# A change to a kernel

A Trainium2 kernel in raw Bass. Each change is traced through the code before it is run; then its result is given, and at the end why.

## The inputs

From the reference program:

~~~python
D_MODEL = 1024
BATCH = 1
SEQ = 512
DEPTH = 2
HEAD_DIM = 64
N_Q_HEADS = 8
N_KV_HEADS = 2
GQA_GROUP = N_Q_HEADS // N_KV_HEADS
WINDOW = 128
ROPE_THETA = 10000.0
RET_HEADS = 4
RET_QK_DIM = 128
RET_V_DIM = 2 * RET_QK_DIM
RET_CHUNK = 128
RET_THETA = 10000.0
D_FF = 4 * D_MODEL
EPS = 1e-6
ATT_Q = N_Q_HEADS * HEAD_DIM
ATT_KV = N_KV_HEADS * HEAD_DIM
RET_QK = RET_HEADS * RET_QK_DIM
RET_V = RET_HEADS * RET_V_DIM
SPLIT_SIZES = (ATT_Q, ATT_KV, ATT_KV, RET_QK, RET_QK, RET_V, RET_V, D_MODEL, D_MODEL)
W_IN = sum(SPLIT_SIZES)
SPLIT_POINTS = tuple(int(v) for v in np.cumsum(SPLIT_SIZES)[:-1])
CHUNK = 64
Q_BLOCK = 128
ATT_HEADS = 8
ATT_HEAD_DIM = 64
IDX_HEADS = 8
IDX_DIM = 64
TOPK_MAX = 256
ROPE_THETA_2 = 500000.0
ROPE_FRACTION_DIV = 4
GLA_HEADS = 4
GLA_DK = 128
GLA_DV = 256
GLA_GATE_RANK = 16
GLA_TAU = 16.0
D_FF_2 = 2816
CONV_WIDTH = 3
LN_EPS = 1e-5
DN_ALPHA = (2.0 * DEPTH) ** 0.25
DN_BETA = (8.0 * DEPTH) ** -0.25
IDXQ_WIDTH = IDX_HEADS * IDX_DIM
def setup_inputs(seed=0):
    out = dict(first_inputs(seed))
    for name, value in second_inputs(seed + 1).items():
        if name != "x":
            out[name + "_2"] = value
    return out
def setup_inputs(seed=0):
    import zlib
    import numpy as np
    out = dict(_drawn_inputs(seed))
    spreads = {}
    factors = {'sinks': 6.766,
     'gla_b_gate_2': 4.4,
     'gla_norm_g_2': 8.0,
     'b_mix_out_2': 2.699,
     'conv_b_2': 6.002}
    for name, (base, spread) in spreads.items():
        noise = np.random.default_rng([zlib.crc32(name.encode()), seed]).standard_normal(out[name].shape)
        drawn = base * np.exp(spread * noise) if base else spread * noise
        out[name] = __import__('jax').numpy.asarray(drawn.astype(out[name].dtype))
    for name, factor in factors.items():
        out[name] = (out[name] * factor).astype(out[name].dtype)
    return out
~~~

## The kernel

This version passes the check below. Parts that the changes do not touch are left out, as marked.

~~~python
from contextlib import ExitStack
import numpy as np
import concourse.bass as bass
from concourse import mybir
F32 = mybir.dt.float32
F32R = mybir.dt.float32r
I32 = mybir.dt.int32
ALU = mybir.AluOpType
ACT = mybir.ActivationFunctionType
AX = mybir.AxisListType.X
P = 128
D = 1024
S = 512
DEPTH = 2
KD = D // P
NB = S // P
EPS = 1e-6
LN_EPS = 1e-5
NEG = -1.0e30
TAKEN = -3.0e38
PANEL = 2048
HD = 64
WINDOW = 128
RET_HEADS, RET_QK, RET_V = 4, 128, 256
D_FF = 4 * D
FF1_GROUPS = 8
TOPK = min(256, S // 4)
GLA_HEADS, GLA_DK, GLA_DV, GLA_RANK, GLA_TAU = 4, 128, 256, 16, 16.0
D_FF2 = 2816
FF2_GROUPS = D_FF2 // (2 * P)
DN_ALPHA = (2.0 * DEPTH) ** 0.25
ROPE_ORDER = np.r_[0:16, 32:48, 16:32, 48:64]
NPA = 33 + 4 * FF1_GROUPS
# ... lines 34 to 39 stand in the diff
def _cols(w, n=256):
    return [_panel(w[:, c:c + n]) for c in range(0, w.shape[1], n)]
def _stream(i):
    out = []
    for l in range(DEPTH):
        w = i["w_in"][l]
        q, k, v, rq, rk, rv, rg, ga, gb = np.split(w, [512, 640, 768, 1280, 1792, 2816, 3840, 4864], axis=1)
        q = q.reshape(D, 2, 4, HD).transpose(0, 2, 1, 3)[..., ROPE_ORDER].reshape(D, 512)
        k = k.reshape(D, 2, HD)[..., ROPE_ORDER].reshape(D, 128)
        wa = i["w_a"][l].reshape(2, 4, HD, D).transpose(1, 0, 2, 3).reshape(512, D)
        qp = _cols(q)
        out += [qp[0], _panel(np.concatenate([k, v], 1)), qp[1]] + _cols(rq) + _cols(rk) + _cols(ga)
        rvp, rgp = _cols(rv), _cols(rg)
        out += [rvp[0]] + _cols(wa, 512) + [rgp[0]]
        for h in range(1, RET_HEADS):
            out += [rvp[h], rgp[h]]
        out += _cols(gb) + _cols(i["w_b"][l]) + _cols(i["w_out"][l])
        up = _cols(i["w_up"][l])
        down = [p for g in range(FF1_GROUPS) for p in _cols(i["w_down"][l][g * 512:(g + 1) * 512], 512)]
        out += up[0:2]
        for g in range(FF1_GROUPS):
            out += up[2 * g + 2:2 * g + 4] + down[2 * g:2 * g + 2]
    for l in range(DEPTH):
        w = i["w_in_2"][l]
        aq, ak, av, iq, ik, iw, gq, gk, gv, glr, gr, ga, gb = np.split(
            w, [512, 1024, 1536, 2048, 2112, 2120, 2632, 3144, 4168, 4184, 5208, 6232], axis=1)
        z = np.zeros((D, 1), np.float32)
        misc = _panel(np.concatenate([ik, glr, np.repeat(z, 16, 1), iw, np.repeat(z, 24, 1)], axis=1))
        out += _cols(iq) + [np.concatenate([misc, np.zeros((P, PANEL // 2), np.float32)], axis=1)] + _cols(aq) + _cols(ak) + _cols(av) + _cols(ga)
        gkp = _cols(gk)
# ... lines 70 to 88 left out
VA = dict(g_mix=0, g_mlp=8, sinks=16)
VB = dict(gla_g=0, b_mix=8, ln1_g=16, ln1_b=24, ln2_g=32, ln2_b=40, conv_b=48, conv_w=92, g_final=224)
VW = 232
def _vectors(i):
    out = np.zeros((2 * DEPTH, P, VW), np.float32)
    for l in range(DEPTH):
        a, b = out[l], out[DEPTH + l]
# ... lines 96 to 106 left out
CA = dict(ident=0, ones=128, decay=512, xi=1024, zeta=1536, mask=1540)
CB = dict(ident=0, ones=128, later=384, total=512, inv=514)
# ... lines 109 to 147 left out
class Steps:
    def __init__(self, eng, name, sem, marks, sems):
        self.eng, self.name, self.sem, self.marks, self.sems = eng, name, sem, marks, sems
        self.n = 0
    def after(self, *names, own=True):
        need = {}
        for name in names:
            if name is None or (name not in self.marks and not self.marks.get("complete")):
                continue
            who, n = self.marks[name]
            need[who] = max(need.get(who, 0), n)
        if own:
            need[self.name] = self.n
        for who, n in need.items():
            if n > 0:
                self.eng.wait_ge(self.sems[who], n)
    def done(self, instruction, *name):
        instruction.then_inc(self.sem, 1)
        self.n += 1
        if name:
            self.marks[name if len(name) > 1 else name[0]] = (self.name, self.n)
def program(nc, stream, x_in, consts_in, rot_in, vec_in, wgate_in, pos_in, out, marks):
    ctx = ExitStack()
    with ctx:
        def sb(name, shape, dt=F32):
            return ctx.enter_context(nc.sbuf_tensor(name, shape, dt))
        def sem(name):
            return ctx.enter_context(nc.semaphore(name))
        X = sb("x", [P, KD, S])
        XH, XL = sb("x_hi", [P, KD, S], F32R), sb("x_lo", [P, KD, S], F32R)
        with nc.sbuf_tensor("scratch", [P, 2 * KD, S], F32) as scratch:
            YSCR = scratch
        YH, YL = sb("y_hi", [P, KD, S], F32R), sb("y_lo", [P, KD, S], F32R)
        WH, WL = sb("w_hi", [P, 2, PANEL], F32R), sb("w_lo", [P, 2, PANEL], F32R)
        RAW = sb("w_raw", [P, 2, PANEL])
        with nc.sbuf_tensor("arena", [P, 28, S], F32) as arena:
            AR = arena
        sb("arena_lower", [P, 12, S])
        OWN_H, OWN_L = {}, {}
        for p in range(2):
            OWN_H[p], OWN_L[p] = sb("own_hi%d" % p, [P, PANEL], F32R), sb("own_lo%d" % p, [P, PANEL], F32R)
        TMP = sb("tmp", [P, 4, S])
        CT = sb("ct", [P, CW])
        ROT = sb("rotary", [P, 2, S])
        VEC = sb("vec", [P, 2, VW])
        ST = sb("stats", [P, 108])
        WG = sb("w_gate", [P, S])
        PS = ctx.enter_context(nc.psum_tensor("ps", [P, 8, S], F32))
        raw_full = [sem("raw_full0"), sem("raw_full1")]
        hi_ready, lo_ready = sem("hi_ready"), sem("lo_ready")
# ... lines 198 to 204 stand in the diff
        conv_begun, tap_added, gelu_done = sem("conv_begun"), sem("tap_added"), sem("gelu_done")
        block = ctx.enter_context(nc.Block())
        def unit(a, n=1):
            return AR[:, a:a + n, :]
        G = unit(20, 8)
        SB = unit(0, 8)
        n_consts = [0]
        def const_dma(eng, dst, src, name):
            if n_consts[0]:
                eng.wait_ge(const_loaded, 16 * n_consts[0])
            eng.dma_start(dst, src).then_inc(const_loaded, 16)
            n_consts[0] += 1
            marks[name] = ("const", 16 * n_consts[0])
        def at_a(l):
            n = NPA * l
            return dict(q=n, kv=n + 1, rq=n + 3, rk=n + 5, ga=n + 7, rv0=n + 11, wa=n + 12, rv=n + 13, gb=n + 21, wb=n + 25,
                        wo=n + 29, ff=n + 33)
        def at_b(l):
            n = DEPTH * NPA + NPB * l
            return dict(iq=n, misc=n + 2, q=n + 3, k=n + 5, v=n + 7, ga=n + 9, gq=n + 13, gk=n + 15, wa=n + 17,
                        gv=n + 19, gb=n + 27, wb=n + 31, wo=n + 35, ff=n + 39)
        own_place = {at(l)["ff"] + p: p for at in (at_a, at_b) for l in range(DEPTH) for p in range(2)}
        own_place.update({at_b(l)["ff"] + 3 * FF2_GROUPS - 2 + p: p for l in range(DEPTH) for p in range(2)})
        own_place.update({at_b(l)["iq" if l == 0 else "misc"] + p: p for l in range(DEPTH) for p in range(2)})
        def columns_used(c):
            return PANEL // 2 if c == at_b(1)["misc"] else PANEL
        def high(c):
            return OWN_H[own_place[c]] if c in own_place else WH[:, c % 2, :]
        def low(c):
            return OWN_L[own_place[c]] if c in own_place else WL[:, c % 2, :]
        @block.sync
        def _(sp):
            for c in range(4):
                k = slice(2 * c, 2 * c + 2)
                sp.dma_start(X[:, k, :], x_in.rearrange("(k p) s -> p k s", p=P)[:, k, :]).then_inc(x_loaded[c], 16)
                marks[("x_in", c)] = ("x%d" % c, 16)
            sp.wait_ge(x_loaded[2], 16)
            with sp.Fori(0, NPANELS // 2) as i:
                for s in range(2):
                    sp.wait_ge(lo_ready, 2 * i + s + 1)
                    sp.dma_start(RAW[:, s, :], stream[bass.ds(2 * i + s, 1), :, :].rearrange("o p n -> p (o n)"))\
                        .then_inc(raw_full[s], 16)
            for k in range(KD):
                sp.wait_ge(sems["act"], marks.get(("b", DEPTH - 1, "ln2_x", k), ("act", 1))[1])
                sp.dma_start(out.rearrange("(k p) s -> p k s", p=P)[:, k, :], X[:, k, :]).then_inc(stored, 16)
            sp.wait_ge(stored, 16 * KD)
        @block.gpsimd
        def _(pool):
            pool.sem_inc(lo_ready, 2)
            def low_half(first, i, j):
                c = first + j
                for o in range(0, columns_used(c), S):
                    if o % (2 * S) == 0:
                        pool.wait_ge(hi_ready, 4 * i + 2 * c + o // (2 * S) + 1)
                    ins = nc.gpsimd.tensor_tensor(low(c)[:, o:o + S], RAW[:, c % 2, o:o + S], high(c)[:, o:o + S].bitcast(F32),
                                                  ALU.subtract)
                ins.then_inc(lo_ready, 1)
            first = 0
            for end in sorted(c for c, p in own_place.items() if p == 0) + [NPANELS]:
                if end > first:
                    with pool.Fori(0, (end - first) // 2) as i:
                        low_half(first, i, 0)
                        low_half(first, i, 1)
# ... lines 268 to 273 stand in the diff
            g1, g2 = FF1_GROUPS * DEPTH, FF2_GROUPS * l
            return 4 * (g1 + g2), 8 * (g1 + g2), 4 * g1 + 2 * g2
        def tiles_b(i):
            return ((8, 9), (10, 11), (12,), (0, 1), (2, 3), (4, 5), (6, 7))[i]
        def columns_b(j):
            return slice(P, S) if 8 <= j < 12 else slice(0, S)
        def dots_behind(j):
            return ((), (), (0, 1), (2, 3), (4, 5), (6, 7), (8, 9), (10, 11))[j]
        def mask_b(b):
            if b == 3:
                return YSCR[:, KD, :]
            o = 18 * S + (0, 128, 384)[b]
            return AR[:, :, :].rearrange("p a s -> p (a s)")[:, o:o + (b + 1) * P]
        def pairs_a(l):
            out = []
            for i in range(16):
                n, j = i // 4, i % 4
                k0, nk = max(n - 1, 0), min(n + 1, 2)
                out.append(dict(nk=nk * P, part=n, q=AR[:, j, n * P:(n + 1) * P], k=AR[:, 4, k0 * P:(k0 + nk) * P],
                                v=lambda kb, k0=k0: AR[:, 5, (k0 + kb) * P:(k0 + kb + 1) * P],
                                mask=CT[:, 1796 - nk * P:1796], sink=2 * j,
                                ready=[("a", l, "v_read"), ("a", l, "roped", 4)],
                                o=lambda m, n=n, j=j: AR[:, 14 + j:14 + j + m, n * P:(n + 1) * P]))
            return out
        def pairs_b(l):
            out = []
            for i in range(16):
                b, j = i // 4, i % 4
                out.append(dict(nk=(b + 1) * P, part=b, q=AR[:, j, b * P:(b + 1) * P], k=AR[:, 4 + j, 0:(b + 1) * P],
                                v=lambda kb, j=j: AR[:, 14 + kb, 2 * j * 64:(2 * j + 2) * 64],
# ... lines 304 to 307 left out
        def dots_kept(i, nk):
            return TMP[:, 2 * (i % 2):2 * (i % 2) + 2, 0:nk]
        def probs(i, nk):
            return YSCR[:, KD + 2:KD + 4, 0:nk] if i % 3 == 2 else TMP[:, 2 * (i % 3):2 * (i % 3) + 2, 0:nk]
# ... lines 312 to 335 left out
        def next_rot(l, t):
            return {("a", DEPTH - 1): 0}.get((t, l), l + 1 if t == "b" and l + 1 < DEPTH else None)
# ... lines 338 to 341 left out
        def bank_of(*name):
            return PS[:, marks.get(("bank",) + name, 0), :]
# ... lines 344 to 360 left out
        def _(pe):
            T = Steps(pe, "pe", sems["pe"], marks, sems)
# ... lines 363 to 420 left out
            def gemm_two(n, banks, ready, high_ready, name, columns):
                for p in range(2):
                    pe.wait_ge(lo_ready, n + p + 3)
                for j, b in enumerate(banks):
# ... lines 425 to 427 left out
                for k in range(KD):
                    T.after(high_ready(k), own=False)
                    for j, b in enumerate(banks):
# ... lines 431 to 433 left out
                    for j, b in enumerate(banks):
# ... lines 435 to 489 left out
            def offset_sum(t, l, which, bank, ready):
                T.after(ready, bank_reader[bank], own=False)
                mm = pe.matmul(PS[:, bank, :], CT[:, 128:256], X[:, 0, :], start=True, stop=True)
                T.done(mm, t, l, which + "_c")
                bank_reader[bank] = (t, l, which + "_shifted", KD - 1)
            def layer_sums(t, l, which, bank):
# ... lines 496 to 501 left out
                token_columns(TMP[:, 1, :], bank + 3, P, False, False)
                T.after((t, l, which + "_sum"), bank_reader[bank + 1], own=False)
                T.done(token_columns(TMP[:, 2, :], bank + 1, OWN_COLUMNS), t, l, which + "_tokens")
                T.after((t, l, which + "_sq", KD - 1), own=False)
                T.done(token_columns(square_of(which, KD - 1), bank + 3, P, False), t, l, which + "_ms")
                spread(bank + 2, (t, l, which + "_minus_mean"), (t, l, which + "_mean"), 0)
                bank_reader[bank + 1] = (t, l, which + "_token_ms")
                bank_reader[bank + 2] = (t, l, which + "_centered", KD - 1)
# ... lines 510 to 519 left out
            def inverse_deviation(bank, t, l, which):
                T.after((t, l, which + "_acc", KD - 2), bank_reader[bank], own=False)
                token_columns(TMP[:, 2, :], bank, P, True, False)
                T.after((t, l, which + "_sq", KD - 1), own=False)
                T.done(token_columns(TMP[:, (KD - 1) % 2, :], bank, P, False), t, l, which + "_ms")
# ... lines 525 to 529 left out
            def attention(pairs, l, t, fillers):
# ... lines 531 to 533 left out
                def scores(i):
                    nk = steps[i][0]["nk"]
                    for u, U in enumerate(steps[i]):
# ... lines 537 to 549 left out
                def outputs(i):
                    n = steps[i][0]["nk"] // P
                    T.after((t, l, "pt_read", i), (t, l, "o_read", i - 1) if i else bank_reader[2], own=False)
                    for u, U in enumerate(steps[i]):
# ... lines 554 to 585 left out
            def mixer_gemms(l, w, t, gates):
                ring[0] = 4
                for i, _ in enumerate(gates):
# ... lines 589 to 606 left out
            def ffn(l, t, ff, groups, kt, base_t, base_d, base_h, h_ready, behind_panel=None, behind_tile=None):
# ... lines 608 to 610 left out
                def first_up():
# ... lines 612 to 623 left out
                    offset_sum(t, l, "ln2", 4, (t, l, "x2_scaled", 0))
# ... lines 625 to 744 left out
            for l in range(DEPTH):
# ... lines 746 to 788 left out
                for h in range(RET_HEADS):
# ... lines 790 to 804 left out
                    for c in range(NB - 1):
                        mm = pe.matmul(PS[:, 6 + c // 2, (c % 2) * 256:(c % 2) * 256 + 256], TMP[:, 1, c * P:(c + 1) * P],
# ... lines 807 to 810 left out
                    for e in range(2):
                        for c in range(NB):
                            ps = PS[:, 4 + e, c * P:(c + 1) * P]
                            mm = pe.matmul(ps, v[:, c, e * P:(e + 1) * P], TMP[:, 0, c * P:(c + 1) * P],
                                           start=True, stop=(c == 0))
                            if c:
                                o = 4 * S + (c - 1) * 256 + e * P
                                mm = pe.matmul(ps, AR[:, o // S, o % S:o % S + P], TMP[:, 2, c * P:(c + 1) * P],
# ... lines 819 to 826 left out
                def sums_of_squares():
                    token_sums(TMP[:, 2, :], 6, (t, l, "n2_acc", KD - 1), (t, l, "n2_ms"))
# ... lines 829 to 834 left out
            for l in range(DEPTH):
# ... lines 836 to 919 left out
                def variance(h):
                    column_sums(lambda e: TMP[:, 0, :], 1, 3, lambda e: (t, l, "o_sq_sum", h),
# ... lines 922 to 961 left out
                for which in ("ln1", "ln2"):
                    if which == "ln2":
# ... lines 964 to 966 left out
                    if (which, l) != ("ln2", DEPTH - 1):
                        keep_clock(bank + 1, 2)
        @block.scalar
        def _(act):
            A = Steps(act, "act", sems["act"], marks, sems)
            def hi(c, k=0, i=0, used=None):
# ... lines 973 to 981 left out
                for o in range(0, columns_used(c), 2 * S):
                    act.activation(wh[:, o:o + 2 * S], RAW[:, s, o:o + 2 * S], ACT.Copy)\
                       .then_inc(hi_ready, PANEL // columns_used(c))
            def panel_used(c):
                who, n = marks.get(("panel", c), ("pe", 1))
                return sems[who], n
# ... lines 988 to 991 left out
            def read(name, dst, func=ACT.Copy, *after, **kw):
                A.after(name, *after)
                A.done(act.activation(dst, bank_of(*name), func, **kw), *(("read",) + name))
            def split_hi(dst, src, after, name, own=True):
                A.after(*after, own=own)
                A.done(act.activation(dst, src, ACT.Copy), *name)
# ... lines 998 to 1002 left out
            def norm_squares(t, l, which, x_ready):
                return squares(lambda k: X[:, k, :], KD, lambda k: TMP[:, k % 2, :], x_ready,
                               lambda k: (t, l, which + "_acc", max(k - 2, 1)) if k >= 2 else None, (t, l, which + "_sq"))
            def root(sums, n, eps, name, after):
                A.after(*after)
                e = 96 if eps == EPS else 97
                A.done(act.activation(TMP[:, 3, :], sums, ACT.Sqrt, scale=1.0 / n, bias=ST[:, e:e + 1]), *name)
            def attention(pairs, l, t, fillers):
# ... lines 1011 to 1028 left out
                def read_transposes(i):
                    w = len(steps[i]) * steps[i][0]["nk"]
                    A.after((t, l, "pt", i), (t, l, "o", i - 2) if i >= 2 else None)
                    A.done(act.activation(probs_t(i, w), PS[:, 6:8, 0:w], ACT.Copy), t, l, "pt_read", i)
                def read_outputs(i):
                    n = len(steps[i])
                    A.after((t, l, "o", i))
                    A.done(act.activation(steps[i][0]["o"](n), PS[:, 2, 0:n * P].rearrange("p (u s) -> p u s", u=n), ACT.Copy),
# ... lines 1037 to 1067 left out
            def mixer_gemms(l, w, t, gates, squared=iter(())):
# ... lines 1069 to 1082 left out
                for p in range(4):
                    if p > 1:
                        hi(w["wb"] + p + 1)
                    if t == "b" and p == 0:
                        for k in range(KD):
                            A.after()
                            A.done(act.activation(X[:, k, :], X[:, k, :], ACT.Identity, scale=DN_ALPHA,
# ... lines 1090 to 1104 left out
            def ffn(l, t, ff, groups, kt, base_t, base_d, base_h):
                per = 2 + (2 if kt == 4 else 1)
                base_c = base_d - 8 * FF1_GROUPS * DEPTH if kt == 2 else 0
# ... lines 1108 to 1131 left out
                def up(gc, gi, i):
# ... lines 1133 to 1135 left out
                    final = kt == 2 and gi == 0 and gc == groups - 1
                    for p in range(2):
# ... lines 1138 to 1140 left out
                        elif final:
# ... lines 1142 to 1150 left out
                        for m in range(2):
                            j = 2 * p + m
                            if kt == 2:
# ... lines 1154 to 1163 left out
                                if final and j == 2:
# ... lines 1165 to 1170 left out
                        if kt == 4:
                            for m in range(2):
# ... lines 1173 to 1176 left out
                                act.activation(YH[:, 4 * buf + j, :], AR[:, 4 + j, :], ACT.Copy).then_inc(hid_hi, 1)
                    if kt == 2:
                        act.wait_ge(hid_ready, base_h + 2 * g + 2)
                        if not (gi == 0 and gc == 0) and not final:
                            next_panel(gc - 1, gi, i)
                        for m in range(2):
                            if not (gi == 0 and gc < 2):
                                act.wait_ge(down_full, CREDIT + base_d + 8 * (g - 1))
                            act.activation(YH[:, 2 * buf + m, :], AR[:, 6 + m, :], ACT.Copy).then_inc(hid_hi, 1)
# ... lines 1186 to 1224 left out
            def norm(t, l, which, squared, bank, second_panel, to_x=False):
# ... lines 1226 to 1234 left out
                for k in range(KD):
                    if to_x and k == 4:
                        hi(second_panel + 1, used=panel_used(second_panel - 3))
                    src = X[:, k, :] if to_x else TMP[:, k % 2, :]
# ... lines 1239 to 1242 left out
            for l in range(DEPTH):
# ... lines 1244 to 1260 left out
                A.done(act.activation(AR[:, 5, :], PS[:, 6, :], ACT.Copy), t, l, "v_read")
# ... lines 1262 to 1287 left out
                def rv_reads(h):
                    hi(w["rv"] + 2 * h + 1)
                    for m in range(2):
                        read((t, l, "rv", h, m), values_a(h)[:, m, :], ACT.Copy, (t, l, "ao_lo", 3),
# ... lines 1292 to 1306 left out
                for h in range(RET_HEADS + 1):
                    run(reads)
                    if h < RET_HEADS:
                        A.after((t, l, "rkt", h), (t, l, "kv", h - 1) if h else (t, l, "pt"))
                        z = CA["zeta"] + h
                        A.done(act.activation(TMP[:, 1, :], PS[:, 5, :], ACT.Copy, scale=CT[:, z:z + 1]), t, l, "kz", h)
# ... lines 1313 to 1320 left out
                    if h < RET_HEADS:
# ... lines 1322 to 1325 left out
                        for e in range(2):
                            A.after((t, l, "r_lo", 2 * h - 1) if h else None)
                            A.done(act.activation(AR[:, 18 + e, :], PS[:, 4 + e, :], ACT.Copy), t, l, "r_copied", h, e)
# ... lines 1329 to 1331 left out
                def stream_hi(k):
                    A.after(("read", t, l, "wo", k), (t, l, "merged_read", k))
                    g = VA["g_mlp"] + k
                    A.done(act.activation(XH[:, k, :], X[:, k, :], ACT.Copy, scale=VEC[:, l % 2, g:g + 1]), t, l, "h2_hi", k)
# ... lines 1336 to 1345 left out
                A.done(act.activation(TMP[:, 2, :], PS[:, 7, :], ACT.Copy), t, l, "n2_spread_read")
# ... lines 1347 to 1349 left out
            norm("f", 0, "n1", norm_squares("f", 0, "n1", lambda k: ("a", DEPTH - 1, "ffn_out", k)), 4,
                 at_b(0)["misc"], to_x=True)
            const_dma(act, VEC[:, 1, :], vec_in[3], "vec3")
            for l in range(DEPTH):
# ... lines 1354 to 1360 left out
                for i in range(7):
                    if i > 2:
                        hi(w["iq"] + i + 1, used=panel_used(w["iq"] + i - 3) if l and i < 5 else None)
                    for j in tiles_b(i):
                        if j == 12:
                            A.after((t, l, "q", j))
                            A.done(act.activation(AR[:, 18, :], bank_of(t, l, "q", j), ACT.Copy), t, l, "small_copied")
                            A.done(act.activation(AR[64:128, j, :], bank_of(t, l, "q", j)[0:64, :], ACT.Copy))
                            A.done(act.activation(AR[0:64, j, :], bank_of(t, l, "q", j)[0:64, :], ACT.Copy),
                                   "read", t, l, "q", j)
                        else:
                            c = columns_b(j)
                            A.after((t, l, "q", j))
                            A.done(act.activation(AR[:, j, c], bank_of(t, l, "q", j)[:, c], ACT.Copy), "read", t, l, "q", j)
# ... lines 1375 to 1377 left out
                def tok_read(name, p, m):
                    u0 = (14 if name == "av" else 4) + 2 * m
                    A.after((t, l, name, p, m))
                    A.done(act.activation(AR[:, u0:u0 + 2, p * 256:(p + 1) * 256],
                                          bank_of(t, l, name, p, m).rearrange("p (a b) -> p a b", a=2), ACT.Copy),
# ... lines 1383 to 1413 left out
                for n in range(NB):
                    A.after((t, l, "gate", n))
                    A.done(act.activation(TMP[:, n, :], PS[:, 4 + n, :], ACT.Abs), t, l, "gate_abs", n)
                for n in range(NB):
                    A.after((t, l, "gate_abs", n), own=False)
                    A.done(act.activation(TMP[:, n, :], TMP[:, n, :], ACT.Exp, scale=-1.0), t, l, "gate_exp", n)
                for n in range(NB):
                    A.after((t, l, "gate_exp", n), own=False)
                    A.done(act.activation(TMP[:, n, :], TMP[:, n, :], ACT.Ln, bias=1.0), t, l, "soft", n)
                hi(w["gv"])
                def decay_read(n):
                    A.after((t, l, "decay", n), (t, l, "la", 3))
                    A.done(act.activation(TMP[:, n, :], PS[:, decay_bank(n), :], ACT.Exp), t, l, "decay_read", n)
# ... lines 1427 to 1435 left out
                def gv_reads(h):
                    hi(w["gv"] + max(2 * h, 1))
                    for m in range(2):
                        A.after((t, l, "gv_mean", h, m), (t, l, "g_out", h - 2, 7) if h >= 2 else None)
                        for c in range(2):
                            e, mean = slice(256 * c, 256 * c + 256), 4 * (h % 2) + 2 * m + c
                            A.done(act.activation(AR[:, 14 + 2 * (h % 2) + m, e], bank_of(t, l, "gv", h, m)[:, e],
                                                  ACT.Identity, bias=ST[:, mean:mean + 1]), "read", t, l, "gv", h, m)
# ... lines 1444 to 1455 left out
                def gla_squares(h):
                    for e in range(2):
                        A.after((t, l, "o_copied", h, e), (t, l, "kd", 3), (t, l, "o_ms", h - 1) if h else None)
                        A.done(act.activation(TMP[:, e, :], AR[:, 18 + e, :], ACT.Square), t, l, "o_sq", h, e)
# ... lines 1460 to 1470 left out
                for h in range(GLA_HEADS + 1):
                    if h:
                        gla_squares(h - 1)
                    run(reads)
                    if h:
                        root(PS[:, 3, :], GLA_DV, LN_EPS, (t, l, "o_ms_read", h - 1), [(t, l, "o_ms", h - 1), "eps"])
                    run(reads)
                    if h:
                        gla_hi(h - 1)
                    run(reads)
                    if h < GLA_HEADS:
                        for e in range(2):
                            A.after((t, l, "g_out", h, 7), (t, l, "r_lo", 2 * h - 1) if h else None)
                            A.done(act.activation(AR[:, 18 + e, :], PS[:, 6 + e, :], ACT.Copy, scale=GLA_DK ** -0.5),
                                   t, l, "o_copied", h, e)
                        marks[(t, l, "o_out_read", h)] = ("act", A.n)
                        if h + 1 < GLA_HEADS:
                            run(reads)
                def layer_squares(which):
                    return squares(lambda k: X[:, k, :], KD, lambda k: square_of(which, k),
                                   lambda k: ("read", t, l, "wo", k) if which == "ln1" else (t, l, "ffn_out", k),
                                   lambda k: None, (t, l, which + "_sq"))
                squaring = layer_squares("ln1")
                mixer_gemms(l, w, t, gates, squaring)
                for which, gain in (("ln1", VB["ln1_g"]), ("ln2", VB["ln2_g"])):
                    if which == "ln2":
                        if l + 1 < DEPTH:
                            hi(at_b(l + 1)["iq"] + 1)
                        warm_root()
                        squaring = layer_squares("ln2")
                    for _ in squaring:
                        pass
# ... lines 1503 to 1508 stand in the diff
                            b = VEC[:, l % 2, gain + k + 8:gain + k + 9]
                            A.after((t, l, which + "_scaled", k), own=False)
                            A.done(act.activation(XH[:, k, :], X[:, k, :], ACT.Identity, bias=b), t, l, which + "_hi", k)
                            if which == "ln2":
                                marks[(t, l + 1, "x_hi", k)] = ("act", A.n)
                        j = k - 2
                        if j >= 0:
                            b = VEC[:, l % 2, gain + j + 8:gain + j + 9]
                            A.after((t, l, which + "_scaled", j), (t, l, which + "_split", j) if split else None, own=False)
                            if which == "ln1":
                                A.after((t, l, "ln1_b"), own=False)
                                A.done(act.activation(X[:, j, :], X[:, j, :], ACT.Identity, scale=DN_ALPHA,
                                                      bias=ST[:, 8 + j:9 + j]), t, l, "x2_scaled", j)
                            else:
                                A.done(act.activation(X[:, j, :], X[:, j, :], ACT.Identity, bias=b), t, l, "ln2_x", j)
                        if which == "ln2" and l + 1 < DEPTH and k in (3, KD + 1):
                            hi(at_b(l + 1)["misc"] + (0 if k == 3 else 1))
                        if (which, k) == ("ln1", 3):
                            hi(w["ff"] + 2, used=panel_used(w["wo"] + 2))
                        if (which, k) == ("ln1", KD + 1):
                            hi(w["ff"] + 3, used=panel_used(w["wo"] + 3))
                    if which == "ln1":
                        ffn(l, t, w["ff"], FF2_GROUPS, 2, *bases(t, l))
        @block.vector
        def _(dve):
            V = Steps(dve, "dve", sems["dve"], marks, sems)
            dve.sem_inc(down_added, CREDIT)
            V.done(dve.memset(ST[:, 96:97], EPS))
            V.done(dve.memset(ST[:, 97:98], LN_EPS), "eps")
# ... lines 1538 to 1540 left out
            def rope(x, swap, name, after, part=TMP[:, 2, :], columns=slice(0, S)):
# ... lines 1542 to 1548 left out
                V.done(dve.tensor_tensor(x, x, part, ALU.add), *name)
            def inverse_root(after):
                V.after(*after)
                V.done(dve.reciprocal(TMP[:, 3, :], TMP[:, 3, :]))
            def sums(src, ready, name):
                for k in range(1, KD if name[2] == "n2_acc" else KD - 1):
                    a = src(0) if k == 1 else TMP[:, 2, :]
                    V.after(ready(0) if k == 1 else None, ready(k))
                    V.done(dve.tensor_tensor(TMP[:, 2, :], a, src(k), ALU.add), *name, k)
                    yield
            def square_sums(t, l, which):
                return sums(lambda k: TMP[:, k % 2, :], lambda k: (t, l, which + "_sq", k), (t, l, which + "_acc"))
            def shift(t, l, which, k):
                V.after((t, l, which + "_c"), (t, l, "x_scaled" if which == "ln1" else "x2_scaled", k), own=False)
                V.done(dve.scalar_tensor_tensor(X[:, k, :], PS[:, 4, :], -1.0 / P, X[:, k, :], ALU.mult, ALU.add),
                       t, l, which + "_shifted", k)
            def layer_tile(t, l, which, m):
                added = {2: (1,), 3: (2,), 4: (3,), 5: (4,), 6: (5,)} if which == "ln1" else {3: (1,), 4: (2,), 5: (3,), 6: (4,)}
                if m:
                    V.after()
                    V.done(dve.tensor_tensor(TMP[:, 2, :], X[:, 0, :] if m == 1 else TMP[:, 2, :], X[:, m, :], ALU.add),
                           t, l, which + "_sum")
                for k in added.get(m, ()):
                    V.after((t, l, which + "_sq", k - 1), (t, l, which + "_sq", k))
                    V.done(dve.tensor_tensor(TMP[:, 1, :], square_of(which, 0) if k == 1 else TMP[:, 1, :],
                                             square_of(which, k), ALU.add), t, l, which + "_sq_sum")
# ... lines 1575 to 1577 left out
            def norm(t, l, which, gain, to_x=False):
# ... lines 1579 to 1581 left out
                def dst(k):
                    return X[:, k, :] if to_x else TMP[:, k % 2, :]
# ... lines 1584 to 1588 left out
                for k in range(KD + 1):
                    if k < KD:
                        V.after(*[hi_name(k - 2), lo_name(k - 2)] if k >= 2 else [(t, l, which + "_spread")], own=False)
                        V.done(dve.scalar_tensor_tensor(dst(k), X[:, k, :], gains[:, k:k + 1], PS[:, spread_bank, :],
# ... lines 1593 to 1596 left out
            def attention(pairs, l, t, beside):
                steps = steps_of(pairs, t)
                last = len(steps) - 1
                def maxima(i):
# ... lines 1601 to 1604 left out
                    for u, U in enumerate(steps[i]):
                        for v in range(2):
# ... lines 1607 to 1609 left out
                            V.done(dve.tensor_tensor_reduce(pr[:, v, e], U["mask"], PS[:, 4 + v, e], -(HD ** -0.5), least,
                                                            ALU.add, ALU.min, ST[:, c + 4 + h:c + 5 + h]), t, l, "s_read", i)
# ... lines 1612 to 1616 left out
                def normalise(i):
# ... lines 1618 to 1621 left out
                    if steps[i][0]["sink"] is not None:
                        V.done(dve.tensor_tensor(sums, sums, ST[:, c + 12:c + 12 + 2 * n], ALU.add))
# ... lines 1624 to 1653 left out
            def angles(l):
# ... lines 1655 to 1660 left out
                V.done(dve.tensor_scalar(turns, angle, 1.0 / (2 * np.pi), 12582912.0, ALU.mult, ALU.add))
                V.after()
                V.done(dve.tensor_scalar(turns, turns, 12582912.0, None, ALU.subtract))
                for part in (6.28125, 2 * np.pi - 6.28125):
                    V.after()
                    V.done(dve.scalar_tensor_tensor(angle, turns, -part, angle, ALU.mult, ALU.add))
                V.after()
                V.done(dve.tensor_scalar(angle, angle, -3.1415925, 3.1415925, ALU.max, ALU.min), "b", l, "angle")
            def rot_tables(l):
# ... lines 1670 to 1674 left out
                V.done(dve.tensor_scalar(ROT[:, 0, :], AR[:, 12, :], -2.0, 1.0, ALU.mult, ALU.add), "b", l, "rot_tables")
            def mixer_gemms(l, t):
# ... lines 1677 to 1679 left out
                for m in range(8):
# ... lines 1681 to 1684 left out
                    V.done(dve.tensor_tensor(G[:, m, :], G[:, m, :], SB[:, m, :], ALU.add), t, l, "merged", m)
# ... lines 1686 to 1689 left out
                def stream_lo(k):
                    g = VA["g_mlp"] + k
                    V.after((t, l, "h2_hi", k), own=False)
                    V.done(dve.scalar_tensor_tensor(XL[:, k, :], X[:, k, :], VEC[:, l % 2, g:g + 1],
# ... lines 1694 to 1698 left out
                for m in range(8):
                    V.after((t, l, "wo", m))
                    V.done(dve.tensor_tensor(X[:, m, :], X[:, m, :], bank_of(t, l, "wo", m), ALU.add), "read", t, l, "wo", m)
# ... lines 1702 to 1713 left out
            def ffn(l, t, groups, kt, base_t, base_d, base_h, adding):
                base_c = (base_d - 8 * FF1_GROUPS * DEPTH) // 2 if kt == 2 else 0
                V.after()
                if kt == 2:
                    for k in range(KD):
                        shift(t, l, "ln2", k)
                    V.after()
                def up(gc, gi, i):
# ... lines 1722 to 1724 left out
                    for p in range(2):
                        if kt == 2:
                            for m in range(2):
                                j = 2 * p + m
                                ch = 2 * g + m + (2 * FF2_GROUPS if p else 0)
                                for tap in (1, 2):
# ... lines 1731 to 1736 left out
                                    ins = dve.scalar_tensor_tensor(AR[:, j, tap:S], PS[:, j, 0:n], wv, AR[:, j, tap:S],
                                                                   ALU.mult, ALU.add)
                                    ins.then_inc(tap_added if tap == 1 else up_read, 1)
                        if kt == 4:
                            for m in range(2):
# ... lines 1742 to 1747 left out
                                dve.scalar_tensor_tensor(AR[:, j, :], PS[:, j, :], 0.0, TMP[:, 2, :], ALU.max, ALU.mult)\
# ... lines 1749 to 1769 left out
                def down(gc, gi, i):
                    g = gc + gi * i
                    for m in range(8):
                        dve.wait_ge(down_full, CREDIT + base_d + 8 * g + m + 1)
                        dve.wait_ge(down_added, CREDIT + base_d + 8 * g + m - 7)
                        dve.tensor_tensor(X[:, m, :], X[:, m, :], PS[:, 4 + m % 4, :], ALU.add).then_inc(down_added, 1)
# ... lines 1776 to 1780 left out
                def down_pair(g):
                    for m in range(8):
                        dve.wait_ge(down_full, CREDIT + base_d + 8 * g + 2 * m + 2)
                        dve.wait_ge(down_added, CREDIT + base_d + 8 * g + m - 7)
                        dve.tensor_tensor(X[:, m, :], X[:, m, :], PS[:, 4 + m % 4, :], ALU.add).then_inc(down_added, 2)
                        dve.wait_ge(down_added, CREDIT + base_d + 8 * g + 2 * m + 2)
                        layer_tile(t, l, "ln2", m)
# ... lines 1788 to 1804 left out
            for l in range(DEPTH):
                t = "a"
                for b in range(4):
                    marks[(t, l, "mask", b)] = marks.get("consts_a", ("const", 16))
# ... lines 1809 to 1828 left out
                for h in range(RET_HEADS + 1):
                    if h:
                        V.after((t, l, "r_sq", h - 1, 0), (t, l, "r_sq", h - 1, 1))
                        V.done(dve.tensor_tensor(AR[:, 2, :], AR[:, 2, :], AR[:, 3, :], ALU.add), t, l, "r_sq_sum", h - 1)
                    if h < RET_HEADS:
                        dec, xi = CA["decay"] + h * P, CA["xi"] + h * P
                        V.after((t, l, "rs", h), (t, l, "r_out", h - 1, 1) if h else (t, l, "pt"))
                        V.done(dve.tensor_tensor(chunks(TMP[:, 0, :]), chunks(PS[:, 4, :]), per_chunk(dec), ALU.mult),
                               t, l, "rs_decayed", h)
                        V.after()
                        V.done(dve.tensor_tensor(chunks(TMP[:, 2, :]), chunks(AR[:, 6 + h, :]), per_chunk(xi), ALU.mult),
                               t, l, "qx", h)
                    if h:
                        inverse_root([(t, l, "r_ms_read", h - 1)])
                        for e in range(2):
                            V.after((t, l, "r_copied", h - 1, e))
                            V.done(dve.tensor_tensor(AR[:, 18 + e, :], AR[:, 18 + e, :], TMP[:, 3, :], ALU.mult))
# ... lines 1846 to 1848 left out
                    if h < RET_HEADS:
# ... lines 1850 to 1853 left out
                        for c in (1, 2):
                            ps = PS[:, 6, 256:512] if c == 1 else PS[:, 7, 0:256]
                            V.after()
                            V.done(dve.scalar_tensor_tensor(flat[:, 256 * c:256 * c + 256], flat[:, 256 * c - 256:256 * c],
                                                            g_chunk, ps, ALU.mult, ALU.add), t, l, "state", h, c + 1)
# ... lines 1859 to 1864 left out
                ffn(l, t, FF1_GROUPS, 4, *bases(t, l), square_sums(*(("a", l + 1) if l + 1 < DEPTH else ("f", 0)), "n1"))
            norm("f", 0, "n1", VB["g_final"], to_x=True)
            for l in range(DEPTH):
# ... lines 1868 to 1889 left out
                def weigh(i):
                    b = 1 + i // 4
                    sc = mask_b(b)
                    for u in (2 * i, 2 * i + 1):
# ... lines 1894 to 1899 left out
                        else:
                            V.done(dve.scalar_tensor_tensor(sc, src, wcol, sc, ALU.mult, ALU.add), t, l, "acc", u)
# ... lines 1902 to 1925 left out
                for n in range(NB):
                    V.after((t, l, "soft", n), (t, l, "ao_hi", 3))
                    V.done(dve.scalar_tensor_tensor(AR[:, 8 + n, :], PS[:, 4 + n, :], 0.0, TMP[:, n, :],
                                                    ALU.min, ALU.subtract), t, l, "la", n)
                branch_gate(l, t)
                for n in range(NB):
                    V.after((t, l, "decay_read", n), *[("read", t, l, "gk", p, n // 2) for p in range(2)])
                    V.done(dve.tensor_tensor(AR[:, 4 + n, :], AR[:, 4 + n, :], TMP[:, n, :], ALU.mult), t, l, "kd", n)
                def state(h, c):
# ... lines 1935 to 1940 left out
                    else:
                        V.done(dve.scalar_tensor_tensor(new, old, ST[:, 64 + 8 * h + c:65 + 8 * h + c], ps,
                                                        ALU.mult, ALU.add), t, l, "state", h, c)
                def value_mean(h, m):
                    mean = ST[:, 4 * (h % 2) + 2 * m:4 * (h % 2) + 2 * m + 2]
                    V.after((t, l, "gv", h, m), ("read", t, l, "gv", h - 2, m) if h >= 2 else None)
                    V.done(dve.tensor_reduce(mean, bank_of(t, l, "gv", h, m).rearrange("p (c e) -> p c e", c=2), AX, ALU.add))
                    V.after()
                    V.done(dve.tensor_scalar(mean, mean, -1.0 / GLA_DV, None, ALU.mult), t, l, "gv_mean", h, m)
                def gate(h):
                    for e in range(2):
                        g = VB["gla_g"] + 2 * h + e
                        V.after((t, l, "o_sq", h, e))
                        V.done(dve.scalar_tensor_tensor(AR[:, 18 + e, :], AR[:, 18 + e, :], VEC[:, l % 2, g:g + 1],
                                                        TMP[:, 3, :], ALU.mult, ALU.mult))
# ... lines 1956 to 1961 left out
                for h in range(GLA_HEADS + 1):
                    for c in range(2):
                        if h < GLA_HEADS:
                            state(h, c)
                    if h + 1 < GLA_HEADS:
                        value_mean(h + 1, 1)
                    if h:
                        V.after((t, l, "o_sq", h - 1, 0), (t, l, "o_sq", h - 1, 1))
                        V.done(dve.tensor_tensor(TMP[:, 0, :], TMP[:, 0, :], TMP[:, 1, :], ALU.add), t, l, "o_sq_sum", h - 1)
                    for c in range(2, 4):
                        if h < GLA_HEADS:
                            state(h, c)
                    if h:
                        inverse_root([(t, l, "o_ms_read", h - 1)])
                    if h < GLA_HEADS:
                        state(h, 4)
                        state(h, 5)
                    if h:
                        gate(h - 1)
                    if h < GLA_HEADS:
                        state(h, 6)
                        state(h, 7)
                    if h + 2 < GLA_HEADS:
                        value_mean(h + 2, 0)
                    if h:
                        for e in range(2):
                            i = 2 * (h - 1) + e
                            lo(YL[:, i, :], AR[:, 18 + e, :], YH[:, i, :], [(t, l, "r_hi", i)], (t, l, "r_lo", i))
                mixer_gemms(l, t)
                for which in ("ln1", "ln2"):
                    if which == "ln2":
                        ffn(l, t, FF2_GROUPS, 2, *bases(t, l), iter(()))
                    bank = 4 if which == "ln1" else 0
                    def centre_all(k):
                        V.after((t, l, which + "_mean"), own=False)
                        V.done(dve.tensor_tensor(X[:, k, :], X[:, k, :], PS[:, bank + 2, :], ALU.add), t, l, which + "_centered", k)
                    minus_mean, sums_of_squares = ST[:, 0:NB], ST[:, 100:104]
                    totals = PS[:, bank + 1, 0:NB * OWN_COLUMNS:OWN_COLUMNS]
                    if which == "ln1":
                        b = VB["ln1_b"]
                        V.after()
                        V.done(dve.tensor_scalar(ST[:, 8:16], VEC[:, l % 2, b:b + KD], DN_ALPHA, None, ALU.mult), t, l, "ln1_b")
                    V.after((t, l, which + "_tokens"))
                    V.done(dve.tensor_scalar(minus_mean, totals, -1.0 / D, None, ALU.mult), t, l, which + "_minus_mean")
                    V.after()
                    V.done(dve.tensor_tensor(ST[:, 4:8], minus_mean, totals, ALU.mult))
                    V.after((t, l, which + "_ms"))
                    V.done(dve.tensor_tensor(sums_of_squares, PS[:, bank + 3, 0:S:P], ST[:, 4:8], ALU.add), t, l, which + "_token_ms")
                    token_inverse(t, l, which)
                    centre_all(0)
# ... lines 2012 to 2018 stand in the diff
                            V.done(dve.scalar_tensor_tensor(X[:, k, :], X[:, k, :], VEC[:, l % 2, g:g + 1],
                                                            PS[:, bank + 3, :], ALU.mult, ALU.mult), t, l, which + "_scaled", k)
                        j = k - 1
                        if k and (which == "ln1" or l + 1 < DEPTH):
                            b = (VB["ln1_b"] if which == "ln1" else VB["ln2_b"]) + j
                            V.after((t, l, which + "_hi", j), own=False)
                            V.done(dve.scalar_tensor_tensor(XL[:, j, :], X[:, j, :], VEC[:, l % 2, b:b + 1],
                                                            XH[:, j, :].bitcast(F32), ALU.add, ALU.subtract),
                                   t, l, which + "_split", j)
                            marks[(t, l, "ln1_lo", j) if which == "ln1" else (t, l + 1, "x_lo", j)] = ("dve", V.n)
def kernel(**inputs):
    import concourse.bacc as bacc
    from concourse.bass_utils import run_bass_kernel_spmd
    i = {k: np.asarray(v) for k, v in inputs.items()}
    consts, rot = _constants()
    wgate = np.zeros((DEPTH, NB, 32, S), np.float32)
    for l in range(DEPTH):
        wgate[l, :, 0:GLA_RANK] = i["gla_w_gate_2"][l]
        wgate[l, :, GLA_RANK] = i["gla_b_gate_2"][l]
    arrays = {
        "stream": _stream(i), "x_t": np.ascontiguousarray(i["x"][0].T), "consts": consts, "rot": rot,
        "vectors": _vectors(i), "w_gate_in": wgate.reshape(DEPTH, P, S),
        "pos": np.ascontiguousarray(np.broadcast_to(i["positions_2"].astype(np.int32), (P, S))),
    }
    def build(marks):
        nc = bacc.Bacc("TRN2", target_bir_lowering=False, num_devices=1)
        args = [nc.dram_tensor(n, a.shape, mybir.dt.from_np(a.dtype), kind="ExternalInput").ap() for n, a in arrays.items()]
        args.append(nc.dram_tensor("y_t", (D, S), F32, kind="ExternalOutput").ap())
        program(nc, *args, marks)
        return nc
    marks = {}
# ... lines 2050 to 2054 left out
~~~

## The check

Each version is built for the chip and then run in the instruction-level simulator with its race detector on. The run must end, and the outputs must be finite and agree with the reference within bounds. A version can fail by a data race, a semaphore race, a deadlock, NaN or inf, wrong values, a read of memory that it has not written, or a refusal by the build. The simulator fills memory that was never written with NaN and refuses most reads of bytes that still belong to an earlier tile. The race detector takes semaphore waits and drains, with what follows from them, as order. Queue order serves between TensorE's matmuls and transposes, except in the row-tile case below; on another engine it does not order a compute instruction's write after an earlier compute instruction's read, whatever the distance. It also counts as data races, when nothing orders them, two engines on one PSUM bank and 32-partition quadrant, reads included; two matmuls from different row tiles of one tiling mode into one bank and quadrant; and two Pool instructions in which different Q7 cores both read or both write the same 16 partitions, the cores being counted from each operand's start partition. A wait on an engine's compute instruction covers its earlier compute instructions. Most reads of SBUF or PSUM bytes last written under another tensor's name are refused, padding included.

## Change 1, to the kernel above

~~~diff
--- before.py
+++ after.py
@@ -34,6 +34,7 @@
 NPB = 39 + 3 * FF2_GROUPS
 NPANELS = DEPTH * (NPA + NPB)
 CREDIT = 8
+POOL_CENTRED = (3, 4, 5, 6, 7)
 def _panel(rows):
     kt = rows.shape[0] // P
     return rows.reshape(kt, P, rows.shape[1]).transpose(1, 0, 2).reshape(P, -1)
@@ -198,7 +199,7 @@
         const_loaded, stored = sem("const_loaded"), sem("stored")
         x_loaded = [sem("x_loaded%d" % c) for c in range(4)]
         up_full, down_full, down_added = sem("up_full"), sem("down_full"), sem("down_added")
-        sems = dict(pe=sem("pe_done"), act=sem("act_done"), dve=sem("dve_done"), const=const_loaded,
+        sems = dict(pool=sem("pool_centred"), pe=sem("pe_done"), act=sem("act_done"), dve=sem("dve_done"), const=const_loaded,
                     up_full=up_full, down_full=down_full, down_added=down_added, x0=x_loaded[0], x1=x_loaded[1], x2=x_loaded[2],
                     x3=x_loaded[3])
         up_read, hid_ready, hid_hi, hid_lo = sem("up_read"), sem("hid_ready"), sem("hid_hi"), sem("hid_lo")
@@ -268,6 +269,11 @@
                 for c in range(end - (end - first) % 2, min(end + 2, NPANELS)):
                     low_half(c, 0, 0)
                 first = end + 2
+            t, l = "b", DEPTH - 1
+            pool.wait_ge(sems["act"], marks.get((t, l, "mean_kept"), ("act", 1))[1])
+            for n, k in enumerate(POOL_CENTRED):
+                pool.tensor_tensor(X[:, k, :], X[:, k, :], TMP[:, 3, :], ALU.add).then_inc(sems["pool"], 1)
+                marks[(t, l, "ln2_centered", k)] = ("pool", n + 1)
         def bases(t, l):
             if t == "a":
                 return 4 * FF1_GROUPS * l, 8 * FF1_GROUPS * l, 4 * FF1_GROUPS * l
@@ -1503,6 +1509,9 @@
                     A.after((t, l, which + "_token_ms"), "eps")
                     A.done(act.activation(ST[:, 100:104], ST[:, 100:104], ACT.Sqrt, scale=1.0 / D, bias=ST[:, 97:98]),
                            t, l, which + "_root")
+                    if which == "ln2" and l == DEPTH - 1:
+                        A.after((t, l, "ln2_mean"))
+                        A.done(act.activation(TMP[:, 3, :], PS[:, 2, :], ACT.Copy), t, l, "mean_kept")
                     split = which == "ln1" or l + 1 < DEPTH
                     for k in range(KD + 2):
                         if k < KD and split:
@@ -2012,7 +2021,7 @@
                     centre_all(1)
                     for k in range(KD + 1):
                         if k < KD:
-                            if k > 1:
+                            if k > 1 and not (which == "ln2" and l == DEPTH - 1 and k in POOL_CENTRED):
                                 centre_all(k)
                             V.after((t, l, which + "_centered", k), (t, l, which + "_spread"), own=False)
                             g = (VB["ln1_g"] if which == "ln1" else VB["ln2_g"]) + k
~~~

### Trace

1. The hunks in order:
   - Constant `POOL_CENTRED = (3, 4, 5, 6, 7)`: five tile indices of X.
   - `sems` gains `pool=sem("pool_centred")`, one more semaphore.
   - The Pool block gains a wait on ACT's count for `mean_kept`. Five `tensor_tensor` adds follow on `X[:, k, :]` with `TMP[:, 3, :]`, each incrementing `pool_centred`, with marks `("b", 1, "ln2_centered", k)`.
   - ACT, for ln2 of the last layer only, copies `PS[:, 2, :]` into `TMP[:, 3, :]` after the `_root` instruction, marked `mean_kept`.
   - DVE skips `centre_all(k)` for k = 3..7 there. It still does 0, 1 and 2.

2. Operand legality on Pool. `pool.tensor_tensor(X[:, k, :], X[:, k, :], TMP[:, 3, :], ALU.add)` has all operands in SBUF: X and TMP are both `sb` tensors of F32. Pool never touches PSUM here, which is why ACT makes the copy. Each operand is [128, 512] from partition 0, so each Q7 core stays on its own 16 partitions. The five adds name five different X tiles and share only a read of TMP, in which each core takes its own partitions. This closes.

3. Pool's place in its stream. Its panel loop runs to `end = NPANELS`, and the new wait follows all of it. Could Pool be needed for a panel while it waits on ACT? All `low_half` work has been issued by then, and its inputs come from `hi_ready`, which ACT raises before the last layer's ln2 (the last layer has no following panel: `if l + 1 < DEPTH` guards those `hi` calls). ACT's `mean_kept` waits on `ln2_token_ms` (DVE), its own count and `ln2_mean` (PE), none of which needs the pool semaphore. No cycle closes.

4. Counts. Increments on `pool_centred` are 1 each, and marks are n + 1: k = 3 → 1, k = 5 → 3, k = 7 → 5. DVE's `V.after((t, l, which + "_centered", k), ...)` resolves `who = "pool"` through `self.sems[who]`, which holds the new entry. At k = 3 DVE waits pool >= 1, and at k = 7 pool >= 5. A wait on the k-th value requires all increments up to it, whichever adds complete first: if add 2 finished ahead of add 1, could the value 1 be met by the wrong add? The check's rule says a wait on an engine's compute instruction covers its earlier compute instructions, and each Pool core's instructions are taken in order. Only Pool increments this semaphore. Closed.

   On the first build, `marks.get(..., ("act", 1))` supplies a default. `Steps.after` skips names not yet in `marks` until `complete` is set, so the forward references are resolved by the later build.

5. Does Pool read and write X after its earlier accessors? The down adds of X are DVE's. ACT's `_root` waits for `ln2_token_ms`, a later DVE instruction than `down_pair`'s adds and `layer_tile`'s sums. ACT's squares of X precede `mean_kept` on ACT, and `A.after` with `own=True` waits for all of them. PE's tokens are ordered before `token_ms`, since DVE waited for `ln2_tokens` and `ln2_ms`. Pool's wait on `mean_kept` inherits all of that, so X tiles 3..7 have no open access. Later, DVE's `_scaled` on tile k waits for Pool's add. ACT's `ln2_x` waits for `ln2_scaled`. Closed.

6. `TMP[:, 3, :]`. Printed users include `root` and `inverse_root`, the attention slots and the gate tiles, all in earlier phases. In the layer norm, `layer_tile` uses `TMP[:, 1, :]` and `TMP[:, 2, :]`. The bodies of `square_of` and `warm_root` are left out, so any use of slot 3 in them cannot be settled here. An ACT use would be earlier on ACT and covered by its own wait. DVE and PE accesses up to `token_ms` and its inputs are ordered before the copy. No fault is printed here.

7. The PSUM read on ACT. For ln2 `bank = 4 if which == "ln1" else 0` gives bank 0, so the mean sits in `PS[:, bank + 2, :]`, bank 2. PE writes it by `spread(bank + 2, ..., (t, l, which + "_mean"), 0)`. The copy waits with `A.after((t, l, "ln2_mean"))`, so it is ordered after PE's write. Name and bytes agree.

   Who else is on bank 2 at that time? DVE runs `token_inverse`, then `centre_all(0)` and `centre_all(1)`, and at k = 2 `centre_all(2)`, because 2 is not in `POOL_CENTRED`. Each executes `dve.tensor_tensor(X[:, k, :], X[:, k, :], PS[:, bank + 2, :], ALU.add)`, a read of bank 2 over all 128 partitions. ACT's copy reads all 128 partitions of the same bank. Is either ordered before the other?

8. From DVE to ACT. The copy's waits are `ln2_mean` on PE and ACT's own count; before it `_root` waited for `ln2_token_ms`. On DVE `token_ms` precedes `token_inverse` and the three `centre_all`. No wait on ACT names `_centered` or any DVE instruction after `token_ms` before the copy, so the copy is not held until DVE has finished with bank 2.

9. From ACT to DVE. `centre_all` has `V.after((t, l, which + "_mean"), own=False)`, a wait on PE only. `token_inverse` is left out, but what it needs from ACT is the square root marked `_root`, whose count is one below that of `mean_kept`. A wait for `_root` lets DVE go exactly when ACT goes on to the copy. The only printed wait for `mean_kept` is Pool's. DVE first waits on Pool at k = 3, after `centre_all(0)`, `(1)` and `(2)` have been issued; that is too late to order them. The `_spread` wait at k = 0 comes after `centre_all(0)` and `(1)`, so it cannot order those two.

10. Does a read beside a read count? The Trainium skill's PSUM page says two engines on one bank and quadrant at once collide, reads against reads included, and that ScalarE read with VectorE read was measured to raise the error. The check states the same as a data race. In time the two also lie close: ACT issues the copy straight after the root, while DVE does a short reciprocal on four columns and then its first centring.

11. Remaining places. `bank_reader[bank + 2] = (t, l, which + "_centered", KD - 1)` now names a Pool mark, with no later user in the last layer. Layer 0 and ln1 do not take the new branches. Values would be right: both paths add the same spread mean once per tile.

12. Weighing: the Pool adds, their counts and their ordering on X hold up. The fault is the new ACT copy out of PSUM bank 2 beside DVE's `centre_all(0)` and `centre_all(1)` on the same bank, with no wait in either direction among the printed lines. The detector, which works from order, should report it on any schedule. No deadlock or build refusal is met earlier. The forecast is a data race of the PSUM-bank kind.

Verdict before the run: it fails with a data race (chance of passing: 6 in 100).

### Result

The version failed with a data race.

~~~text
PsumBankConflict: PSUM bank conflict (core 0): Activation READ(ps) and the earlier DVE READ(ps) both use PSUM bank 2, partitions 0-31, and nothing orders them: the earlier instruction is DVE instruction #2307 and engine Activation is only synchronized with DVE instructions through #2304.
Prior Instruction I-25784 : DVE TensorTensor wait:S[pe_done]>=721 out=[dt.float32@x_set+512:[[4096, 128], [1, 512]]] in=[dt.float32@x_set+512:[[4096, 128], [1, 512]], dt.float32@ps_set+1024:[[4096, 128], [1, 512]]] op=AluOpType.add  update:S[dve_done]++1
Current Instruction I-20288 : ACT Activation wait:S[act_done]>=896 out=[dt.float32@tmp_set+1536:[[2048, 128], [1, 512]]] in=[dt.float32@ps_set+1024:[[4096, 128], [1, 512]], 0, 1, 0] func=ActivationFunctionType.Copy  update:S[act_done]++1
~~~

## Trying a fix

Steps 7 to 9 found this. DVE #2307 adds into `x_set+512`, so it is `centre_all(1)`; ACT's copy knows DVE only through #2304. The copy must also follow `centre_all(2)`, bank 2's last DVE read, which precedes DVE's first wait on Pool.

~~~diff
--- before.py
+++ after.py
@@ -1511,5 +1511,5 @@
                            t, l, which + "_root")
                     if which == "ln2" and l == DEPTH - 1:
-                        A.after((t, l, "ln2_mean"))
+                        A.after((t, l, "ln2_mean"), (t, l, "ln2_centered", 2))
                         A.done(act.activation(TMP[:, 3, :], PS[:, 2, :], ACT.Copy), t, l, "mean_kept")
                     split = which == "ln1" or l + 1 < DEPTH
~~~

The copy now starts after all three DVE reads of bank 2, and tiles 3 to 7 no longer read it on DVE. Before `centre_all(2)`, DVE needs ACT's root and PE's spread, not `mean_kept`, so no printed cycle arises. The mark is DVE's, so Pool's counts stand. Remaining risks are the left-out uses of `TMP[:, 3, :]` and a fault in Pool's adds that the first report hid; both look small. Chance of passing: 88 in 100.

The patched version passed the check.

The run confirms that the wait on `ln2_centered` for tile 2 closes the race and that the patched version ends without deadlock; the patched version was not run on a chip. It cures the fault and keeps the Pool adds. It gives up the overlap of the copy, and so of Pool's adds, with DVE's first three centrings and with its scalings of tiles 0 and 1, which DVE issues before `centre_all(2)`. That DVE needs ACT's root rests on the left-out `token_inverse`. The check asks for no other mend.

## Why change 1 failed

The deciding rule stands in the check and in the Trainium skill's PSUM page: two engines on one bank and quadrant need an order between them, reads included. Before the change no such order was needed between ACT and DVE here: in these lines DVE alone read the mean's bank, and its wait on `_mean` ordered that after PE's write.

A chip would be harmed if the reads overlap: the page measures ScalarE read with VectorE read raising `PSUM_COLLISION`, with mostly wrong data for colliding readers. The overlap itself is not run.

The trace in hindsight. Steps 7 to 9 decided it, and the message confirms step 8. Step 9 left `token_inverse` unseen; for `centre_all(1)` the run settles both directions, since the message knows ACT to be ordered only after #2304, and the DVE read came earlier in the run, so it did not wait for the copy. Step 12 names `centre_all(0)` and `centre_all(1)`; no printed wait orders `centre_all(2)` against the copy either, so a wait on tile 1 alone would have left that read open.

Step 6's doubt about left-out users of `TMP[:, 3, :]` is settled for the check by the patched version, which keeps the copy into that slot and Pool's reads of it.

To carry over. When a change adds a PSUM read on a second engine, look for an order, by waits or by what follows from them, between it and every other engine's access to that bank and quadrant, reads included; a common wait on the producing matmul does not order two readers.
